# A change to a kernel

A Trainium2 kernel in Tile for eight cores. Each change is traced through the code before it is run; then its result is given, and at the end why.

## The inputs

From the reference program:

~~~python
D_MODEL = 1024
BATCH = 1
SEQ = 1024
DEPTH = 2
GRID_W = 64
CTX_LEN = 256
MLA_HEADS = 8
MLA_NOPE_DIM = 64
MLA_ROPE_DIM = 32
MLA_V_DIM = 64
MLA_Q_RANK = 256
MLA_KV_RANK = 128
MLA_QK_DIM = MLA_NOPE_DIM + MLA_ROPE_DIM
GDN_HEADS = 4
GDN_HEAD_DIM = 128
GDN_WIDTH = GDN_HEADS * GDN_HEAD_DIM
GDN_CONV = 5
GDN_CHUNK = 64
N_DIR = 2
D_MIX = MLA_HEADS * MLA_V_DIM + GDN_WIDTH
D_FF = 4 * D_MODEL
ROPE_THETA = 10000.0
NORM_EPS = 1e-6
Q_BLOCK = 128
IN_SIZES = (MLA_Q_RANK, MLA_KV_RANK, MLA_ROPE_DIM, 3 * GDN_WIDTH, GDN_WIDTH, N_DIR * GDN_HEADS, N_DIR * GDN_HEADS)
D_IN = MLA_Q_RANK + MLA_KV_RANK + MLA_ROPE_DIM + 4 * GDN_WIDTH + 2 * N_DIR * GDN_HEADS
kernel_name = "hybrid_mla_gdn_prefix_dit"
_drawn_inputs = setup_float32
def setup_float32(seed: int = 0) -> dict:
    key = jax.random.key(0)
    ks = jax.random.split(key, 24)
    f32 = jnp.float32
    L = DEPTH
    def nrm(k, shape, scale):
        return jax.random.normal(k, shape, f32) * scale
    def gain(k, shape):
        return 1.0 + 0.02 * jax.random.normal(k, shape, f32)
    dt = jnp.exp(jax.random.uniform(ks[14], (L, N_DIR, GDN_HEADS), f32, math.log(1e-3), math.log(1e-1)))
    return {
        "x": nrm(ks[0], (BATCH, SEQ, D_MODEL), 1.0),
        "c": nrm(ks[1], (BATCH, D_MODEL), 1.0),
        "ctx": nrm(ks[2], (BATCH, CTX_LEN, D_MODEL), 1.0),
        "c_ctx": nrm(ks[3], (D_MODEL,), 1.0),
        "w_ada": nrm(ks[4], (L, D_MODEL, 6 * D_MODEL), 0.5 * D_MODEL ** -0.5),
        "b_ada": nrm(ks[5], (L, 6 * D_MODEL), 0.01),
        "norm1_g": gain(ks[6], (L, D_MODEL)),
        "w_in": nrm(ks[7], (L, D_MODEL, D_IN), D_MODEL ** -0.5),
        "q_a_g": gain(ks[8], (L, MLA_Q_RANK)),
        "w_q_b": nrm(ks[9], (L, MLA_Q_RANK, MLA_HEADS * MLA_QK_DIM), MLA_Q_RANK ** -0.5),
        "kv_a_g": gain(ks[10], (L, MLA_KV_RANK)),
        "w_kv_b": nrm(ks[11], (L, MLA_KV_RANK, MLA_HEADS * (MLA_NOPE_DIM + MLA_V_DIM)), MLA_KV_RANK ** -0.5),
        "conv_w": nrm(ks[12], (L, GDN_CONV, 3 * GDN_WIDTH), GDN_CONV ** -0.5),
        "a_log": jnp.log(jax.random.uniform(ks[13], (L, N_DIR, GDN_HEADS), f32, 1.0, 16.0)),
        "dt_bias": dt + jnp.log(-jnp.expm1(-dt)),
        "gdn_norm_g": gain(ks[15], (L, GDN_HEAD_DIM)),
        "w_out": nrm(ks[16], (L, D_MIX, D_MODEL), D_MIX ** -0.5),
        "norm2_g": gain(ks[17], (L, D_MODEL)),
        "w_ff1": nrm(ks[18], (L, D_MODEL, D_FF), D_MODEL ** -0.5),
        "w_ff2": nrm(ks[19], (L, D_FF, D_MODEL), D_FF ** -0.5),
        "final_norm_g": gain(ks[20], (D_MODEL,)),
    }
def setup_float32(seed=0):
    import zlib
    import numpy as np
    out = dict(_drawn_inputs(seed))
    spreads = {}
    factors = {'ctx': 3.812,
     'c_ctx': 2.847,
     'norm1_g': 8.0,
     'q_a_g': 8.0,
     'kv_a_g': 8.0,
     'gdn_norm_g': 8.0,
     'norm2_g': 4.438,
     'final_norm_g': 2.942}
    for name, (base, spread) in spreads.items():
        noise = np.random.default_rng([zlib.crc32(name.encode()), seed]).standard_normal(out[name].shape)
        drawn = base * np.exp(spread * noise) if base else spread * noise
        out[name] = __import__('jax').numpy.asarray(drawn.astype(out[name].dtype))
    for name, factor in factors.items():
        out[name] = (out[name] * factor).astype(out[name].dtype)
    return out
def setup_inputs():
    return {k: jnp.asarray(v).astype(jnp.bfloat16) for k, v in setup_float32(0).items()}
~~~

## The kernel

This version passes the check below. Parts that the changes do not touch are left out, as marked.

~~~python
from concourse import mybir
import concourse.bass as bass
import numpy as np
from concourse.kernels.custom_comms.mesh import tile_mesh_allgather_device, tile_mesh_alltoall_device
BF = mybir.dt.bfloat16
F32 = mybir.dt.float32
F16 = mybir.dt.float16
AF = mybir.ActivationFunctionType
ALU = mybir.AluOpType
AX = mybir.AxisListType
G = [list(range(8))]
C8 = ("core_a", "core_b", "hbm")
EPS = 1e-6
NW = 9
SETLN = "natural_log_exp_and_others"
SETSI = "silu_and_others"
def input_shard_spec():
    return {
        "x": (None, C8, None),
        "ctx": (None, C8, None),
        "w_ada": (None, None, C8),
        "b_ada": (None, C8),
        "w_q_b": (None, None, C8),
        "w_kv_b": (None, None, C8),
    }
def _consts():
    i = np.arange(128)
    P, Q = i[:, None], i[None, :]
    f16 = [np.eye(128), 60000.0 * np.eye(128), -60000.0 * (P > Q)]
    for bs in (1, 2, 4, 8, 16, 32, 64):
        same = (P // (2 * bs)) == (Q // (2 * bs))
        f16.append(-1.0 * (same & ((P // bs) % 2 == 0) & ((Q // bs) % 2 == 1)))
    f16.append(-1.0 * (((P // 2) == (Q // 2)) & (P % 2 == 1) & (Q % 2 == 0)))
    c16 = np.concatenate([np.asarray(a, np.float16) for a in f16], axis=1)
    c32 = np.concatenate([(P <= Q).astype(np.float32), (P < 4).astype(np.float32), (P >= 4).astype(np.float32)], axis=1)
    dirs = np.tile(np.array([[1.0, 0.0]] * 4 + [[0.0, 1.0]] * 4, np.float32).reshape(1, 16), (128, 1))
    n = np.arange(1024)
    inv = (10000.0 ** (-np.arange(8, dtype=np.float32) / 8)).astype(np.float32)
    ang = np.concatenate([(n // 64)[:, None] * inv, (n % 64)[:, None] * inv], axis=1)
    cs, sn = np.cos(ang).T, np.sin(ang).T
    tab = np.concatenate([cs, cs, sn, sn], axis=0).astype(np.float32)
    return c16, c32, tab, dirs
def kernel(tc, ins, outs):
    nc = tc.nc
    V, A, T, GP, SY = nc.vector, nc.scalar, nc.tensor, nc.gpsimd, nc.sync
    c16_np, c32_np, tab_np, dir_np = _consts()
    c16_d = nc.inline_tensor(c16_np, name="cst16")
    c32_d = nc.inline_tensor(c32_np, name="cst32")
    tab_d = nc.inline_tensor(tab_np, name="ropetab")
    dir_d = nc.inline_tensor(dir_np, name="dirsel")
    tabq_d = nc.inline_tensor((tab_np * np.float32(96.0 ** -0.5)).astype(np.float16), name="ropetabq")
    fence = [None]
    NS = mybir.DependencyInfo(mybir.DependencyClass.NoSync, mybir.DependencyReason.DATA)
    tabops = []
    def to_table(name):
        f = A.preload_act_table_set(name)
        for o in tabops:
            tc.add_manual_dep(f.ins, o.ins.name, NS, reason="table order")
        tabops.clear()
        return f
    def act(out, in_, func, **kw):
        r = A.activation(out, in_, func, **kw)
        if func in (AF.Exp, AF.Ln) and fence[0] is not None:
            tc.add_manual_dep(r.ins, fence[0].ins.name, NS, reason="table order")
            tabops.append(r)
        return r
    with tc.sbuf_pool(name="sb", bufs=1) as P, tc.sbuf_pool(name="wp", bufs=NW) as WP, \
            tc.psum_pool(name="psA", bufs=4) as PA, tc.psum_pool(name="psB", bufs=4) as PB:
        def sb(shape, dt, name, tag=None):
            return P.tile(shape, dt, name=name, tag=tag or name)
        def psa(p, n, dt=F32):
            t = PA.tile([128, 512 if dt == F32 else 1024], dt, name="psa", tag="psa")
            return t[0:p, 0:n]
        def psb(p, n, dt=F32):
            t = PB.tile([128, 512 if dt == F32 else 1024], dt, name="psb", tag="psb")
            return t[0:p, 0:n]
        rowc = sb([28, 128], BF, "rowc")
        A.dma_start(out=rowc[0:8, :], in_=ins["c"][0].rearrange("(k p) -> k p", p=128))
        A.dma_start(out=rowc[8:16, :], in_=ins["c_ctx"][:].rearrange("(k p) -> k p", p=128))
        c16 = sb([128, 11 * 128], F16, "c16")
        A.dma_start(out=c16[:, 0:128], in_=c16_d[:, 0:128])
        A.dma_start(out=rowc[16:28, :], in_=ins["b_ada"][:, :].rearrange("l (k p) -> (l k) p", p=128))
        xl = sb([128, 1024], BF, "xl", "t_snd")
        SY.dma_start(out=xl[:], in_=ins["x"][0])
        xcx = sb([32, 1024], BF, "xcx", "t_osnd")
        SY.dma_start(out=xcx[:], in_=ins["ctx"][0])
        rows = sb([48, 128], BF, "rows")
        cvr = sb([120, 128], BF, "cvr")
        ald = sb([8, 2, 2], BF, "ald")
        c32 = sb([128, 130], F32, "c32")
        tabk = sb([64, 128], F32, "tabk")
        dirt = sb([128, 2], F32, "dirt")
        tabq = sb([64, 1024], F16, "tabq")
        wqs = sb([128, 2, 2, 128], BF, "wqs")
        wkvs = sb([128, 2, 128], BF, "wkvs")
        def wslot():
            return WP.tile([128, 4096], BF, name="w", tag="w")
        stream, gate = [], [None]
        SYNC = mybir.DependencyInfo(mybir.DependencyClass.Sync, mybir.DependencyReason.DATA)
        def wdma(out, in_):
            d = SY.dma_start(out=out, in_=in_)
            if len(stream) >= 3:
                tc.add_manual_dep(d.ins, stream[-3].ins.name, SYNC, reason="bounded prefetch")
            if gate[0] is not None:
                tc.add_manual_dep(d.ins, gate[0][0].ins.name, SYNC, reason="prefetch window")
                gate[0] = (gate[0][0], gate[0][1] - 1) if gate[0][1] > 1 else None
            stream.append(d)
        def load_cols(src, c0, n, extra=None, nsplit=2):
            w = wslot()
            v = w[:].rearrange("p (k c) -> p k c", k=8)
            kk = 8 // nsplit
            for q in range(nsplit):
                wdma(out=v[:, q * kk:(q + 1) * kk, 0:n],
                             in_=src[q * kk * 128:(q + 1) * kk * 128, c0:c0 + n].rearrange("(k p) c -> p k c", p=128))
            if extra is not None:
                e0, en = extra
                wdma(out=v[:, :, n:n + en], in_=src[:, e0:e0 + en].rearrange("(k p) c -> p k c", p=128))
            return v
        def load_ada(l):
            return [load_cols(ins["w_ada"][l], 0, 512), load_cols(ins["w_ada"][l], 512, 256)]
        def load_win(l, then=None):
            s = ins["w_in"][l]
            m = load_cols(s, 0, 416, extra=(2464, 16))
            if then is not None:
                then()
            r = [load_cols(s, 416 + 512 * i, 512) for i in range(3)]
            return r + [m, load_cols(s, 1952, 512)]
        def load_wout(l):
            return [load_cols(ins["w_out"][l], 512 * i, 512) for i in range(2)]
        def load_w1(l):
            return [load_cols(ins["w_ff1"][l], 512 * i, 512) for i in range(8)]
        def load_w2(l):
            r = []
            for i in range(8):
                w = wslot()
                v = w[:].rearrange("p (k c) -> p k c", k=4)
                for q in range(2):
                    wdma(out=v[:, 2 * q:2 * q + 2, :],
                                 in_=ins["w_ff2"][l][i * 512 + q * 256:i * 512 + (q + 1) * 256, :].rearrange("(k p) c -> p k c", p=128))
                r.append(v)
            return r
        wada = load_ada(0)
        GP.dma_start(out=rows[0:16, :], in_=ins["norm1_g"][:, :].rearrange("l (k p) -> (l k) p", p=128))
        GP.dma_start(out=rows[16:32, :], in_=ins["norm2_g"][:, :].rearrange("l (k p) -> (l k) p", p=128))
        GP.dma_start(out=rows[32:40, :], in_=ins["final_norm_g"][:].rearrange("(k p) -> k p", p=128))
        GP.dma_start(out=rows[40:44, :], in_=ins["q_a_g"][:, :].rearrange("l (k p) -> (l k) p", p=128))
        GP.dma_start(out=rows[44:46, :], in_=ins["kv_a_g"][:, :])
        GP.dma_start(out=rows[46:48, :], in_=ins["gdn_norm_g"][:, :])
        pidA = SY.partition_id()
        def small_loads():
            SY.dma_start(out=tabk[:], in_=tab_d[:, bass.ds(pidA * 128, 128)])
            SY.dma_start(out=dirt[:], in_=dir_d[:, bass.ds(pidA * 2, 2)])
            for l in range(2):
                qsrc = ins["w_q_b"][l].rearrange("(k p) c -> p k c", p=128)
                SY.dma_start(out=wqs[:, l, :, 0:32], in_=qsrc[:, :, 64:96])
                SY.dma_start(out=wqs[:, l, :, 32:48], in_=qsrc[:, :, 80:96])
                SY.dma_start(out=wqs[:, l, :, 48:64], in_=qsrc[:, :, 64:80])
                SY.dma_start(out=wqs[:, l, :, 64:128], in_=qsrc[:, :, 0:64])
                SY.dma_start(out=wkvs[:, l, 0:64], in_=ins["w_kv_b"][l][:, 64:128])
                SY.dma_start(out=wkvs[:, l, 64:128], in_=ins["w_kv_b"][l][:, 0:64])
            SY.dma_start(out=c32[:], in_=c32_d[:, :])
        win = load_win(0, small_loads)
        SY.dma_start(out=c16[:, 128:1408], in_=c16_d[:, 128:1408])
        SY.dma_start(out=tabq[:], in_=tabq_d[:, :])
        ident = c16[:, 0:128]
        bigI = c16[:, 128:256]
        negU = c16[:, 256:384]
        def negm(i):
            return c16[:, (3 + i) * 128:(4 + i) * 128]
        negL1 = c16[:, 10 * 128:11 * 128]
        Uf = c32[:, 0:128]
        dsel = c32[0:8, 128:130]
        idb = sb([128, 128], BF, "idb")
        V.tensor_copy(idb[:], ident)
        ones_b = sb([128, 128], BF, "ones_b")
        V.memset(ones_b[:], 1.0)
        ones1024 = sb([128, 128], BF, "ones1024")
        V.memset(ones1024[:], 1.0 / 1024)
        ones256 = sb([128, 128], BF, "ones256")
        V.memset(ones256[:], 1.0 / 256)
        ones128 = sb([128, 128], BF, "ones128")
        V.memset(ones128[:], 1.0 / 128)
        onesf = sb([128, 128], F32, "onesf")
        V.memset(onesf[:], 1.0)
        epst = sb([128, 1], F32, "epst")
        V.memset(epst[:], EPS)
# ... lines 187 to 194 left out
        A.dma_start(out=ald[:, :, 0], in_=ins["a_log"].rearrange("l d h -> (d h) l"))
        A.dma_start(out=ald[:, :, 1], in_=ins["dt_bias"].rearrange("l d h -> (d h) l"))
        A.dma_start(out=cvr[:], in_=ins["conv_w"][:, :, :].rearrange("l t (b p) -> (l t b) p", p=128))
# ... lines 198 to 200 left out
        def ada(l, w):
            ps = psa(128, 12).rearrange("p (m v) -> p m v", v=2)
            for m in range(6):
                wv = w[m // 4]
                mm = m % 4
                for k in range(8):
                    T.matmul(ps[:, m, :], lhsT=wv[:, k, mm * 128:(mm + 1) * 128], rhs=scT[:, :, k],
                             start=(k == 0), stop=(k == 7))
            my = sb([128, 6, 2], F32, "mymod%d" % l)
            V.tensor_tensor(my[:], ps, colc[:, 16 + 6 * l:22 + 6 * l].unsqueeze(2).to_broadcast([128, 6, 2]), ALU.add)
            tile_mesh_allgather_device(tc, mods[l][:].rearrange("p r m v -> p r (m v)"),
                                       my[:].rearrange("p m v -> p (m v)"), "R p f -> S p R f", replica_groups=G, stream="m")
# ... lines 213 to 231 left out
        Vt = sb([128, 10, 65], F16, "Vt")
        GP.memset(Vt[:, :, 64:65], 1.0)
        ebuf = sb([128, 10, 12, 8], F16, "ebuf")
        GP.memset(ebuf[:, 0, :, :], 0.0)
        GP.memset(ebuf[:, 9, :, :], 0.0)
        cvw = sb([128, 120], F32, "cvw")
        nexpa = sb([8, 2], F32, "nexpa")
        dtb = sb([8, 2], F32, "dtb")
        def late_consts():
            cv_ps = psa(128, 120, BF)
            T.transpose(cv_ps, cvr[:, :], idb[0:120, 0:120])
            V.tensor_copy(cvw[:], cv_ps)
            act(nexpa[:], ald[:, :, 0], AF.Exp)
            V.tensor_scalar(nexpa[:], nexpa[:], -1.0, None, ALU.mult)
            V.tensor_copy(dtb[:], ald[:, :, 1])
        def make_diag(l):
            diag = sb([128, 12, 5, 128], BF, "diag", "t_diag")
            for b in range(12):
                for t in range(5):
                    V.tensor_scalar(diag[:, b, t, :], ident, cvw[:, 60 * l + 12 * t + b:60 * l + 12 * t + b + 1], None, ALU.mult)
            return diag
        pidV = V.partition_id()
        pidP = GP.partition_id()
        pidS = A.partition_id()
        def rev(pid, i):
            return i + (pid // 4) * (7 - 2 * i)
        def modv(l, i, v):
            return mods[l][:].rearrange("p r m v -> p (r m) v")[:, 8 * i:8 * i + 8, v]
        def rstd_from(ps_ap, out):
            n = ps_ap.shape
            act(ps_ap, ps_ap, AF.Ln, bias=epst[:, 0:1])
            act(out, ps_ap, AF.Exp, scale=-0.5)
        def norm_mod(l, gcol, ish, isc, N, name):
            sq = sb([128, 8, 160], BF, "sq", "t_sq")
            ss = psa(128, N)
            for hlf in range(2):
                act(sq[:, 4 * hlf:4 * hlf + 4, 0:N], xT[:, 4 * hlf:4 * hlf + 4, 0:N], AF.Square)
                for k in range(4 * hlf, 4 * hlf + 4):
                    T.matmul(ss, lhsT=ones1024[:], rhs=sq[:, k, 0:N], start=(k == 0), stop=(k == 7))
            rstd_from(ss, ss)
            nv = 2 if N == 160 else 1
            am = sb([128, 2, 8], F32, "am")
            for v in range(nv):
                V.scalar_tensor_tensor(am[:, v, :], modv(l, isc, v), 1.0, gcol, ALU.add, ALU.mult)
            xr = sb([128, 8, 160], F32, "xr", "t_xr")
            h = sb([128, 8, 160], F16, "h", "t_h")
            for hlf in range(2):
                V.tensor_tensor(xr[:, 4 * hlf:4 * hlf + 4, 0:N], xT[:, 4 * hlf:4 * hlf + 4, 0:N],
                                ss.unsqueeze(1).to_broadcast([128, 4, N]), ALU.mult)
                for k in range(4 * hlf, 4 * hlf + 4):
                    if k % 2 == 0:
                        V.tensor_scalar(h[:, k, 0:128], xr[:, k, 0:128], am[:, 0, k:k + 1], modv(l, ish, 0)[:, k:k + 1], ALU.mult, ALU.add)
                    else:
                        A.activation(h[:, k, 0:128], xr[:, k, 0:128], AF.Identity, scale=am[:, 0, k:k + 1], bias=modv(l, ish, 0)[:, k:k + 1])
                    if nv == 2:
                        (GP if k % 2 == 0 else V).tensor_scalar(h[:, k, 128:160], xr[:, k, 128:160], am[:, 1, k:k + 1],
                                                                modv(l, ish, 1)[:, k:k + 1], ALU.mult, ALU.add)
            return h
        def mm8(out, wv, c0, n, h, N=160):
            for k in range(8):
                T.matmul(out, lhsT=wv[:, k, c0:c0 + n], rhs=h[:, k, 0:N], start=(k == 0), stop=(k == 7))
        def layer(l, win, diag):
# ... lines 294 to 296 left out
            if l == 1:
                GP.memset(qT[32:34, :], 0.0)
            h = norm_mod(l, cols[:, 8 * l:8 * l + 8], 0, 1, 160, "n1")
            V.tensor_scalar(wm[:, :, 432:448], wm[:, :, 400:416], -1.0, None, ALU.mult)
            V.tensor_copy(wm[:, :, 448:464], wm[:, :, 384:400])
            if l == 0:
                late_consts()
            lat = psb(128, 480).rearrange("p (b t) -> p b t", b=3)
            for b in range(3):
                mm8(lat[:, b, :], wm, b * 128, 128, h)
            lsq = sb([128, 3, 160], BF, "lsq")
            act(lsq[:], lat, AF.Square)
            abp = psb(8, 320).rearrange("p (b t) -> p b t", b=2)
            mm8(abp[:, 0, :], wm, 416, 8, h)
            mm8(abp[:, 1, :], wm, 424, 8, h)
            krp = psb(128, 320).rearrange("p (b t) -> p b t", b=2)
            mm8(krp[0:32, 0, :], wm, 384, 32, h)
            mm8(krp[32:64, 0, :], wm, 432, 32, h)
            lss = psb(128, 320).rearrange("p (b t) -> p b t", b=2)
            T.matmul(lss[:, 0, :], lhsT=ones256[:], rhs=lsq[:, 0, :], start=True, stop=False)
            T.matmul(lss[:, 0, :], lhsT=ones256[:], rhs=lsq[:, 1, :], start=False, stop=True)
            T.matmul(lss[:, 1, :], lhsT=ones128[:], rhs=lsq[:, 2, :], start=True, stop=True)
            gt = sb([8, 2, 160], F32, "gt")
# ... lines 320 to 336 left out
            kpr = sb([32, 8, 160], F16, "kpr")
            tile_mesh_allgather_device(tc, kpr[:], kps[:], "R p f -> S p R f", replica_groups=G, stream="m")
            ge = sb([8, 2, 160], F32, "ge")
            act(ge[:], gt[:], AF.Abs)
            act(ge[:], ge[:], AF.Exp, scale=-1.0)
            act(ge[:], ge[:], AF.Ln, bias=1.0)
            V.scalar_tensor_tensor(gt[:], gt[:], 0.0, ge[:], ALU.max, ALU.add)
            gbs = sb([8, 2, 2, 160], F32, "gbs", "t_cq")
            V.tensor_scalar(gbs[:, 0, 0, :], gt[:, 0, :], nexpa[:, l:l + 1], None, ALU.mult)
            act(gbs[:, 0, 1, :], gt[:, 1, :], AF.Exp, scale=-1.0)
            sfence = to_table(SETSI)
            V.tensor_copy(gbs[:, 1, :, 0:128], gbs[:, 0, :, 0:128][:, :, ::-1])
            V.tensor_copy(gbs[:, 1, :, 128:160], gbs[:, 0, :, 128:160][:, :, ::-1])
            gsel = sb([8, 2, 160], F32, "gsel")
            V.tensor_scalar(gsel[:], gbs[:, 0], dsel[:, 0:1], None, ALU.mult)
            V.scalar_tensor_tensor(gsel[:], gbs[:, 1], dsel[:, 1:2], gsel[:], ALU.mult, ALU.add)
            grc = sb([1, 8, 320], F32, "grc", "t_gbo")
            tile_mesh_alltoall_device(tc, grc[:], gsel[:].rearrange("p b t -> p (b t)"), "R (S a) f -> S a R f", replica_groups=G, stream="g")
            pb = sb([128, 12, 2, 132], F16, "pb", "t_pb")
            for q in range(4):
                ps = psa(128, 480).rearrange("p (b t) -> p b t", b=3)
                for bb in range(3):
                    b = 3 * q + bb
                    mm8(ps[:, bb, :], win[b // 4], (b % 4) * 128, 128, h)
                (V.tensor_copy if q % 2 == 0 else A.copy)(pb[:, 3 * q:3 * q + 3, 0, 2:130], ps[:, :, 0:128])
                (V.tensor_copy if q % 2 == 1 else A.copy)(pb[:, 3 * q:3 * q + 3, 1, 2:34], ps[:, :, 128:160])
            edg = sb([128, 12, 8], F16, "edg")
            GP.tensor_copy(edg[:, :, 0:4].rearrange("p b (r t) -> p b r t", r=2), pb[:, :, :, 2:4])
            GP.tensor_copy(edg[:, :, 4:6], pb[:, :, 0, 128:130])
            GP.tensor_copy(edg[:, :, 6:8], pb[:, :, 1, 32:34])
            tile_mesh_allgather_device(tc, ebuf[:, 1:9].rearrange("p r b e -> p r (b e)"),
                                       edg[:].rearrange("p b e -> p (b e)"), "R p f -> S p R f", replica_groups=G, stream="e")
            sz = sb([128, 4, 160], F16, "sz")
            def silu(out, in_):
                s = A.activation(out, in_, AF.Silu)
                tc.add_manual_dep(s.ins, sfence.ins.name, NS, reason="table order")
                tabops.append(s)
            for q in range(2):
                zp = psa(128, 320).rearrange("p (b t) -> p b t", b=2)
                for bb in range(2):
                    mm8(zp[:, bb, :], win[4], (2 * q + bb) * 128, 128, h)
                silu(sz[:, 2 * q:2 * q + 2, :], zp)
            if l == 0:
                diag = make_diag(0)
            cn = sb([1, 2, 8, 32], F32, "cn", "t_osnd")
            gv = grc[:].rearrange("o r (b t) -> o b r t", b=2)
            V.tensor_scalar(cn[:], gv[:, :, :, 128:160], dirt[0:1, 0:1], None, ALU.mult)
            for j in range(2):
                V.scalar_tensor_tensor(cn[:, j], gv[:, j, ::-1, 128:160], dirt[0:1, 1:2], cn[:, j], ALU.mult, ALU.add)
            gcp = psa(128, 20)
            for j in range(2):
                for s in range(8):
                    T.matmul(gcp[:, 8 * j + s:8 * j + s + 1], lhsT=grc[0:1, s, 160 * j:160 * j + 128], rhs=onesf[0:1, 0:1],
                             start=True, stop=True)
                for c in range(2):
                    T.matmul(gcp[:, 16 + 2 * j + c:17 + 2 * j + c], lhsT=cn[0:1, j, 4 * c:4 * c + 4, :].rearrange("o r t -> o (r t)"),
                             rhs=onesf[0:1, 0:1], start=True, stop=True)
            gcol = sb([128, 2, 10], F32, "gcol")
            gl8 = gcp[:, 0:16].rearrange("p (j s) -> p j s", j=2)
            V.tensor_scalar(gcol[:, :, 2:10], gl8, dirt[:, 0:1], None, ALU.mult)
            V.scalar_tensor_tensor(gcol[:, :, 2:10], gl8[:, :, ::-1], dirt[:, 1:2], gcol[:, :, 2:10], ALU.mult, ALU.add)
            V.tensor_copy(gcol[:, :, 0:2], gcp[:, 16:20].rearrange("p (j c) -> p j c", j=2))
            V.tensor_copy(pb[:, :, :, 0:2],
                          ebuf[:, bass.ds(pidV, 1), :, 4:8].rearrange("p a b (r t) -> p (a b) r t", r=2))
            V.tensor_copy(pb[:, :, 0, 130:132], ebuf[:, bass.ds(pidV + 2, 1), :, 0:2].rearrange("p a b t -> p (a b) t"))
            V.tensor_copy(pb[:, :, 1, 34:36], ebuf[:, bass.ds(pidV + 2, 1), :, 2:4].rearrange("p a b t -> p (a b) t"))
            cq = sb([128, 12, 164], F16, "cq", "t_cq")
            for q in range(4):
                ps = psa(128, 492).rearrange("p (b t) -> p b t", b=3)
                for bb in range(3):
                    b = 3 * q + bb
                    src = pb[:, b].rearrange("p r t -> p (r t)")
                    for t in range(5):
                        T.matmul(ps[:, bb, :], lhsT=diag[:, b, t, :], rhs=src[:, t:t + 164], start=(t == 0), stop=(t == 4))
                silu(cq[:, 3 * q:3 * q + 3, :], ps)
            fence[0] = to_table(SETLN)
# ... lines 413 to 432 left out
            def attention():
# ... lines 434 to 437 left out
                def tokview(b, piece):
                    if piece == 0:
                        return ag4[:, :, b, 128:160]
                    return ag4[:, 4 * (piece - 1):4 * piece, b, 0:128]
                PIECES = ((1, 256, 512), (2, 768, 512), (0, 0, 256))
# ... lines 443 to 531 left out
            steps = attention()
            def pump(n=1):
                for _ in range(n):
                    next(steps, None)
            def c3(ap):
                return ap.rearrange("p (c t) -> p c t", t=128)
            GRP = ((0, 4), (4, 4), (8, 2))
# ... lines 539 to 570 left out
            L = sb([128, 10, 128], F16, "L", "t_h")
            for (c0, n) in GRP:
                et = psa(128, n * 128, F16)
                for c in range(n):
                    T.transpose(c3(et)[:, c, :], E[:, c0 + c, :], ident)
                A.copy(L[:, c0:c0 + n], c3(et))
            pump(6)
            o3 = sb([128, 3, 1280], F16, "o3", "t_pb")
            for i in range(8):
                sP = rcv[:, bass.ds(rev(pidP, i), 1), :].rearrange("p a (j t) -> p (a j) t", j=3)
                GP.tensor_copy(o3[:, :, 32 * i:32 * i + 32], sP[:, :, 128:160])
                s = rcv[:, bass.ds(rev(pidV, i), 1), :].rearrange("p a (j t) -> p (a j) t", j=3)
                arrived = V.tensor_copy(o3[:, :, 256 + 128 * i:384 + 128 * i], s[:, :, 0:128])
            Xt = sb([128, 10, 128], F16, "Xt", "t_cq")
            k3t = sb([128, 3, 10, 128], F16, "k3t", "t_snd")
            kbg, ktl, vbt = k3t[:, 0], k3t[:, 1], k3t[:, 2]
            qd = sb([128, 10, 128], F16, "qd", "t_csq")
            for (c0, n) in ((2, 4), (6, 4), (0, 2)):
                for d0 in range(c0, c0 + n, 2):
                    kq = psa(128, 512).rearrange("p (c j t) -> p c j t", c=2, j=2)
                    for c in range(2):
                        cs = slice((d0 + c) * 128, (d0 + c + 1) * 128)
                        T.matmul(kq[:, c, :, :], lhsT=o3[:, 1, cs], rhs=o3[:, 0:2, cs], start=True, stop=True)
                    for c in range(2):
                        V.scalar_tensor_tensor(L[:, d0 + c], kq[:, c, 1, :], gcol[:, 1, d0 + c:d0 + c + 1],
                                               L[:, d0 + c], ALU.mult, ALU.mult)
                    V.tensor_tensor(dqk[:, d0:d0 + 2], kq[:, :, 0, :], E[:, d0:d0 + 2], ALU.mult)
                idn = ident.unsqueeze(1).to_broadcast([128, n, 128])
                V.tensor_tensor(Lm[:, c0:c0 + n], L[:, c0:c0 + n], negL1.unsqueeze(1).to_broadcast([128, n, 128]), ALU.mult)
                V.tensor_tensor(Xt[:, c0:c0 + n], Lm[:, c0:c0 + n], idn, ALU.add)
                xp_ = psa(128, n * 128)
                for c in range(n):
# ... lines 603 to 611 left out
            def tok_major(c0, n):
                kp = psa(128, n * 128, F16)
                vp = psa(128, n * 128, F16)
                for c in range(n):
                    cs = slice((c0 + c) * 128, (c0 + c + 1) * 128)
                    T.transpose(c3(kp)[:, c, :], o3[:, 1, cs], ident)
                    T.transpose(c3(vp)[:, c, :], o3[:, 2, cs], ident)
                for c in range(n):
                    A.activation(kbg[:, c0 + c], c3(kp)[:, c, :], AF.Identity, scale=bg[:, c0 + c:c0 + c + 1])
                    A.activation(ktl[:, c0 + c], c3(kp)[:, c, :], AF.Identity, scale=etl[:, c0 + c:c0 + c + 1])
                V.tensor_tensor(vbt[:, c0:c0 + n], c3(vp), gcol[:, 1, c0:c0 + n].unsqueeze(2).to_broadcast([128, n, 128]), ALU.mult)
            IGRP = ((2, 4), (6, 4), (0, 2))
            for li in range(1, 7):
                bs = 1 << li
                nb = 128 // (2 * bs)
                Y = Ys[li % 2]
                def half(t, c, s):
                    return t[:, c, :].rearrange("p (n s b) -> p n s b", s=2, b=bs)[:, :, s, :]
                def halves(t, c0, n, s):
                    return t[:, c0:c0 + n, :].rearrange("p c (n s b) -> p (c n) s b", s=2, b=bs)[:, :, s, :]
                mk = negm(li).rearrange("p (n s b) -> p n s b", s=2, b=bs)[:, :, 1, :]
                for (c0, n) in IGRP:
# ... lines 634 to 645 left out
                    if li < 6:
                        zt = psa(128, n * 64)
                        zt3 = zt.rearrange("p (c n b) -> p c n b", n=nb, b=bs)
                        for c in range(n):
                            T.matmul(zt3[:, c], lhsT=Y[:, c0 + c, :], rhs=half(Xt, c0 + c, 0), start=True, stop=False)
                            T.matmul(zt3[:, c], lhsT=ident, rhs=half(Xt, c0 + c, 0), start=False, stop=True)
                        A.copy(halves(Xt, c0, n, 0), zt.rearrange("p (c b) -> p c b", b=bs))
                        if li < 5:
                            GP.memset(halves(Y, c0, n, 1), 0.0)
                    pump(1)
                if li == 2:
                    tok_major(0, 2)
                elif li == 3:
                    tok_major(2, 4)
                elif li == 4:
                    tok_major(6, 4)
                elif li == 5 and l == 0:
                    ada(1, wada1)
            nwT = sb([128, 10, 128], F16, "nwT", "t_rn")
            for (c0, n) in GRP:
                wp_ = psa(128, n * 128)
                for c in range(n):
                    T.matmul(c3(wp_)[:, c, :], lhsT=kbg[:, c0 + c, :], rhs=X[:, c0 + c, :], start=True, stop=True)
                A.mul(nwT[:, c0:c0 + n], c3(wp_), -1.0)
            osnd = sb([128, 8, 160], F16, "osnd", "t_osnd")
            S16 = None
            for c in range(10):
                vp = psa(128, 128)
                T.matmul(vp, lhsT=X[:, c, :], rhs=vbt[:, c, :], start=True, stop=(c == 0))
                if c > 0:
                    T.matmul(vp, lhsT=nwT[:, c, :], rhs=S16[:], start=False, stop=True)
                vn = P.tile([128, 128], F16, name="vn", tag="vn", bufs=2)
                V.tensor_copy(vn[:], vp)
                need_o = c >= 2 or not last
                Sn = P.tile([128, 128], F16, name="S16", tag="S16", bufs=2)
                if c < 9:
                    sp = psa(128, 128)
                    T.matmul(sp, lhsT=ktl[:, c, :], rhs=vn[:], start=True, stop=True)
                    if c == 0:
                        V.tensor_copy(Sn[:], sp)
                    else:
                        V.scalar_tensor_tensor(Sn[:], S16[:], gl[:, c:c + 1], sp, ALU.mult, ALU.add)
                if need_o:
                    op = psa(128, 128)
                    if c > 0:
                        T.matmul(op, lhsT=S16[:], rhs=qd[:, c, :], start=True, stop=False)
                    T.matmul(op, lhsT=vn[:], rhs=dqk[:, c, :], start=(c == 0), stop=True)
                    sc = 128.0 ** -0.5
                    if c >= 2:
                        A.mul(osnd[:, bass.ds(rev(pidS, c - 2), 1), 0:128].rearrange("p a t -> p (a t)"), op, sc)
                    else:
                        for q in range(4):
                            A.mul(osnd[:, bass.ds(rev(pidS, 4 * c + q), 1), 128:160].rearrange("p a t -> p (a t)"),
                                  op[:, 32 * q:32 * q + 32], sc)
                S16 = Sn
                pump(1)
            pump(100)
            N = 128 if last else 160
            pst = sb([128, 4, 640], F32, "pst", "t_gbo")
            orc = pst[:, 0].bitcast(F16).rearrange("p (r t) -> p r t", r=8)
            mix = pst[:, 1].bitcast(F16).rearrange("p (r t) -> p r t", r=8)
# ... lines 707 to 719 left out
            def out_half(ks):
                for m in range(8):
                    for k in ks:
                        T.matmul(ob[m // 3][:, m % 3, :], lhsT=wout[m // 4][:, k, (m % 4) * 128:(m % 4) * 128 + 128], rhs=mix[:, k, 0:N],
                                 start=(k == 0 and m % 3 == 0), stop=(k == 7), skip_group_check=True)
# ... lines 725 to 737 left out
            def resid(m, ps, gi):
                V.scalar_tensor_tensor(xT[:, m, 0:128], ps[:, 0:128], modv(l, gi, 0)[:, m:m + 1], xT[:, m, 0:128], ALU.mult, ALU.add)
                if not last:
                    V.scalar_tensor_tensor(xT[:, m, 128:160], ps[:, 128:160], modv(l, gi, 1)[:, m:m + 1], xT[:, m, 128:160], ALU.mult, ALU.add)
# ... lines 742 to 745 left out
            ft = sb([128, 32, 160], BF, "ft", "t_big1")
            ntile = 3 if N == 160 else 4
            m = 0
            while m < 32:
                nn = min(ntile, 32 - m)
                ps = psa(128, nn * N).rearrange("p (b t) -> p b t", b=nn)
                for bb in range(nn):
                    mm8(ps[:, bb, :], w1[(m + bb) // 4], ((m + bb) % 4) * 128, 128, h2, N)
                rt = P.tile([128, 4, 160], F16, name="rt_", tag="rt_", bufs=2)
                A.activation(rt[:, 0:nn, 0:N], ps, AF.Relu)
                V.tensor_tensor(ft[:, m:m + nn, 0:N], rt[:, 0:nn, 0:N], rt[:, 0:nn, 0:N], ALU.mult)
                m += nn
            ndiag = make_diag(1) if l == 0 else None
            banks = [psb(128, 3 * N if b < 2 else 2 * N).rearrange("p (b t) -> p b t", t=N) for b in range(3)]
            for kt in range(32):
                for m in range(8):
                    T.matmul(banks[m // 3][:, m % 3, :], lhsT=w2[kt // 4][:, kt % 4, m * 128:(m + 1) * 128], rhs=ft[:, kt, 0:N],
                             start=(kt == 0 and m % 3 == 0), stop=(kt == 31), skip_group_check=True)
            for m in range(8):
                resid(m, banks[m // 3][:, m % 3, :], 5)
            return nxt, ndiag
        win1, diag1 = layer(0, win, None)
        layer(1, win1, diag1)
# ... lines 769 to 775 left out
        rstd_from(ss, fr[:])
        yb = sb([128, 8, 128], BF, "yb", "t_osnd")
        for k in range(8):
            V.scalar_tensor_tensor(yb[:, k, :], xT[:, k, 0:128], cols[:, 32 + k:33 + k], fr[:], ALU.mult, ALU.mult)
        yo = sb([128, 1024], BF, "yo", "t_snd")
        for hf in range(2):
            yp = psa(128, 512, BF).rearrange("p (k t) -> p k t", k=4)
            for k in range(4):
                T.transpose(yp[:, k, :], yb[:, 4 * hf + k, :], idb[:])
            A.copy(yo[:, 512 * hf:512 * hf + 512].rearrange("p (k t) -> p k t", k=4), yp)
        for hf in range(2):
            yall = sb([128, 8, 512], BF, "yall%d" % hf, "t_y%d" % hf)
            tile_mesh_allgather_device(tc, yall[:], yo[:, 512 * hf:512 * hf + 512], "R p f -> S p R f", replica_groups=G)
            (SY if hf == 0 else A).dma_start(
                out=outs[0][0, :, 512 * hf:512 * hf + 512].rearrange("(r p) f -> p r f", p=128), in_=yall[:])
~~~

## The check

Each version is built for the chip and then run in the instruction-level simulator with its race detector on. The run must end, and the outputs must be finite and agree with the reference within bounds. A version can fail by a data race, a semaphore race, a deadlock, NaN or inf, wrong values, a read of memory that it has not written, or a refusal by the build. The simulator fills memory that was never written with NaN and refuses most reads of bytes that still belong to an earlier tile. Tile gives a tile its slot at its first write; tiles of one tag take their slots in the order in which the code first writes them, while other ready work may be reordered; a deadlock over slots is found when the kernel is built.

## Change 1, to the kernel above

~~~diff
--- before.py
+++ after.py
@@ -32,21 +32,25 @@
         f16.append(-1.0 * (same & ((P // bs) % 2 == 0) & ((Q // bs) % 2 == 1)))
     f16.append(-1.0 * (((P // 2) == (Q // 2)) & (P % 2 == 1) & (Q % 2 == 0)))
     c16 = np.concatenate([np.asarray(a, np.float16) for a in f16], axis=1)
-    c32 = np.concatenate([(P <= Q).astype(np.float32), (P < 4).astype(np.float32), (P >= 4).astype(np.float32)], axis=1)
+    c32 = np.concatenate([(P <= Q).astype(np.float32), (P < 4).astype(np.float32), (P >= 4).astype(np.float32),
+                          np.eye(128, 8, dtype=np.float32)], axis=1)
+    sh = np.zeros((32, 224), np.float32)
+    sh[np.arange(32), 96 + np.arange(32)] = 1.0
     dirs = np.tile(np.array([[1.0, 0.0]] * 4 + [[0.0, 1.0]] * 4, np.float32).reshape(1, 16), (128, 1))
     n = np.arange(1024)
     inv = (10000.0 ** (-np.arange(8, dtype=np.float32) / 8)).astype(np.float32)
     ang = np.concatenate([(n // 64)[:, None] * inv, (n % 64)[:, None] * inv], axis=1)
     cs, sn = np.cos(ang).T, np.sin(ang).T
     tab = np.concatenate([cs, cs, sn, sn], axis=0).astype(np.float32)
-    return c16, c32, tab, dirs
+    return c16, c32, tab, dirs, sh
 def kernel(tc, ins, outs):
     nc = tc.nc
     V, A, T, GP, SY = nc.vector, nc.scalar, nc.tensor, nc.gpsimd, nc.sync
-    c16_np, c32_np, tab_np, dir_np = _consts()
+    c16_np, c32_np, tab_np, dir_np, sh_np = _consts()
     c16_d = nc.inline_tensor(c16_np, name="cst16")
     c32_d = nc.inline_tensor(c32_np, name="cst32")
     tab_d = nc.inline_tensor(tab_np, name="ropetab")
+    sh_d = nc.inline_tensor(sh_np, name="shiftid")
     dir_d = nc.inline_tensor(dir_np, name="dirsel")
     tabq_d = nc.inline_tensor((tab_np * np.float32(96.0 ** -0.5)).astype(np.float16), name="ropetabq")
     fence = [None]
@@ -87,7 +91,8 @@
         rows = sb([48, 128], BF, "rows")
         cvr = sb([120, 128], BF, "cvr")
         ald = sb([8, 2, 2], BF, "ald")
-        c32 = sb([128, 130], F32, "c32")
+        c32 = sb([128, 138], F32, "c32")
+        shf = sb([32, 224], F32, "shf")
         tabk = sb([64, 128], F32, "tabk")
         dirt = sb([128, 2], F32, "dirt")
         tabq = sb([64, 1024], F16, "tabq")
@@ -149,6 +154,9 @@
         pidA = SY.partition_id()
         def small_loads():
             SY.dma_start(out=tabk[:], in_=tab_d[:, bass.ds(pidA * 128, 128)])
+            SY.dma_start(out=c32[:], in_=c32_d[:, :])
+        def late_loads():
+            SY.dma_start(out=shf[:], in_=sh_d[:, :])
             SY.dma_start(out=dirt[:], in_=dir_d[:, bass.ds(pidA * 2, 2)])
             for l in range(2):
                 qsrc = ins["w_q_b"][l].rearrange("(k p) c -> p k c", p=128)
@@ -158,8 +166,8 @@
                 SY.dma_start(out=wqs[:, l, :, 64:128], in_=qsrc[:, :, 0:64])
                 SY.dma_start(out=wkvs[:, l, 0:64], in_=ins["w_kv_b"][l][:, 64:128])
                 SY.dma_start(out=wkvs[:, l, 64:128], in_=ins["w_kv_b"][l][:, 0:64])
-            SY.dma_start(out=c32[:], in_=c32_d[:, :])
         win = load_win(0, small_loads)
+        late_loads()
         SY.dma_start(out=c16[:, 128:1408], in_=c16_d[:, 128:1408])
         SY.dma_start(out=tabq[:], in_=tabq_d[:, :])
         ident = c16[:, 0:128]
@@ -170,6 +178,7 @@
         negL1 = c16[:, 10 * 128:11 * 128]
         Uf = c32[:, 0:128]
         dsel = c32[0:8, 128:130]
+        id8 = c32[0:8, 130:138]
         idb = sb([128, 128], BF, "idb")
         V.tensor_copy(idb[:], ident)
         ones_b = sb([128, 128], BF, "ones_b")
@@ -244,11 +253,12 @@
             act(nexpa[:], ald[:, :, 0], AF.Exp)
             V.tensor_scalar(nexpa[:], nexpa[:], -1.0, None, ALU.mult)
             V.tensor_copy(dtb[:], ald[:, :, 1])
-        def make_diag(l):
+        def make_diag(l, after):
             diag = sb([128, 12, 5, 128], BF, "diag", "t_diag")
             for b in range(12):
                 for t in range(5):
-                    V.tensor_scalar(diag[:, b, t, :], ident, cvw[:, 60 * l + 12 * t + b:60 * l + 12 * t + b + 1], None, ALU.mult)
+                    d = V.tensor_scalar(diag[:, b, t, :], ident, cvw[:, 60 * l + 12 * t + b:60 * l + 12 * t + b + 1], None, ALU.mult)
+                    tc.add_manual_dep(d.ins, after.ins.name, NS, reason="after the norm")
             return diag
         pidV = V.partition_id()
         pidP = GP.partition_id()
@@ -261,6 +271,7 @@
             n = ps_ap.shape
             act(ps_ap, ps_ap, AF.Ln, bias=epst[:, 0:1])
             act(out, ps_ap, AF.Exp, scale=-0.5)
+        hlast = [None]
         def norm_mod(l, gcol, ish, isc, N, name):
             sq = sb([128, 8, 160], BF, "sq", "t_sq")
             ss = psa(128, N)
@@ -280,7 +291,7 @@
                                 ss.unsqueeze(1).to_broadcast([128, 4, N]), ALU.mult)
                 for k in range(4 * hlf, 4 * hlf + 4):
                     if k % 2 == 0:
-                        V.tensor_scalar(h[:, k, 0:128], xr[:, k, 0:128], am[:, 0, k:k + 1], modv(l, ish, 0)[:, k:k + 1], ALU.mult, ALU.add)
+                        hlast[0] = V.tensor_scalar(h[:, k, 0:128], xr[:, k, 0:128], am[:, 0, k:k + 1], modv(l, ish, 0)[:, k:k + 1], ALU.mult, ALU.add)
                     else:
                         A.activation(h[:, k, 0:128], xr[:, k, 0:128], AF.Identity, scale=am[:, 0, k:k + 1], bias=modv(l, ish, 0)[:, k:k + 1])
                     if nv == 2:
@@ -301,6 +312,7 @@
             V.tensor_copy(wm[:, :, 448:464], wm[:, :, 384:400])
             if l == 0:
                 late_consts()
+                diag = make_diag(0, hlast[0])
             lat = psb(128, 480).rearrange("p (b t) -> p b t", b=3)
             for b in range(3):
                 mm8(lat[:, b, :], wm, b * 128, 128, h)
@@ -350,8 +362,15 @@
             gsel = sb([8, 2, 160], F32, "gsel")
             V.tensor_scalar(gsel[:], gbs[:, 0], dsel[:, 0:1], None, ALU.mult)
             V.scalar_tensor_tensor(gsel[:], gbs[:, 1], dsel[:, 1:2], gsel[:], ALU.mult, ALU.add)
-            grc = sb([1, 8, 320], F32, "grc", "t_gbo")
-            tile_mesh_alltoall_device(tc, grc[:], gsel[:].rearrange("p b t -> p (b t)"), "R (S a) f -> S a R f", replica_groups=G, stream="g")
+            gtp = psb(128, 32).rearrange("p (s j) -> p s j", j=4)
+            for j in range(2):
+                T.matmul(gtp[:, :, j], lhsT=gsel[:, j, 0:128], rhs=id8, start=True, stop=True)
+                T.matmul(gtp[0:32, :, 2 + j], lhsT=gsel[:, j, 128:160], rhs=id8, start=True, stop=True)
+            gsn = sb([128, 8, 4], F32, "gsn")
+            V.tensor_copy(gsn[:, :, 0:2], gtp[:, :, 0:2])
+            V.tensor_copy(gsn[0:32, :, 2:4], gtp[0:32, :, 2:4])
+            grv = sb([128, 8, 4], F32, "grv")
+            tile_mesh_alltoall_device(tc, grv[:], gsn[:], replica_groups=G, stream="g")
             pb = sb([128, 12, 2, 132], F16, "pb", "t_pb")
             for q in range(4):
                 ps = psa(128, 480).rearrange("p (b t) -> p b t", b=3)
@@ -376,26 +395,18 @@
                 for bb in range(2):
                     mm8(zp[:, bb, :], win[4], (2 * q + bb) * 128, 128, h)
                 silu(sz[:, 2 * q:2 * q + 2, :], zp)
-            if l == 0:
-                diag = make_diag(0)
-            cn = sb([1, 2, 8, 32], F32, "cn", "t_osnd")
-            gv = grc[:].rearrange("o r (b t) -> o b r t", b=2)
-            V.tensor_scalar(cn[:], gv[:, :, :, 128:160], dirt[0:1, 0:1], None, ALU.mult)
-            for j in range(2):
-                V.scalar_tensor_tensor(cn[:, j], gv[:, j, ::-1, 128:160], dirt[0:1, 1:2], cn[:, j], ALU.mult, ALU.add)
-            gcp = psa(128, 20)
-            for j in range(2):
-                for s in range(8):
-                    T.matmul(gcp[:, 8 * j + s:8 * j + s + 1], lhsT=grc[0:1, s, 160 * j:160 * j + 128], rhs=onesf[0:1, 0:1],
-                             start=True, stop=True)
-                for c in range(2):
-                    T.matmul(gcp[:, 16 + 2 * j + c:17 + 2 * j + c], lhsT=cn[0:1, j, 4 * c:4 * c + 4, :].rearrange("o r t -> o (r t)"),
-                             rhs=onesf[0:1, 0:1], start=True, stop=True)
             gcol = sb([128, 2, 10], F32, "gcol")
-            gl8 = gcp[:, 0:16].rearrange("p (j s) -> p j s", j=2)
-            V.tensor_scalar(gcol[:, :, 2:10], gl8, dirt[:, 0:1], None, ALU.mult)
-            V.scalar_tensor_tensor(gcol[:, :, 2:10], gl8[:, :, ::-1], dirt[:, 1:2], gcol[:, :, 2:10], ALU.mult, ALU.add)
-            V.tensor_copy(gcol[:, :, 0:2], gcp[:, 16:20].rearrange("p (j c) -> p j c", j=2))
+            gview = grv[:].rearrange("p s j -> p j s")
+            V.tensor_scalar(gcol[:, :, 2:10], gview[:, 0:2, :], dirt[:, 0:1], None, ALU.mult)
+            V.scalar_tensor_tensor(gcol[:, :, 2:10], gview[:, 0:2, ::-1], dirt[:, 1:2], gcol[:, :, 2:10], ALU.mult, ALU.add)
+            cn = sb([32, 2, 8], F32, "cn")
+            V.tensor_scalar(cn[:], gview[0:32, 2:4, :], dirt[0:32, 0:1], None, ALU.mult)
+            V.scalar_tensor_tensor(cn[:], gview[0:32, 2:4, ::-1], dirt[0:32, 1:2], cn[:], ALU.mult, ALU.add)
+            cn4 = cn[:].rearrange("p j (c q) -> p j c q", q=4)
+            gcp = psb(128, 4).rearrange("p (j c) -> p j c", j=2)
+            for q in range(4):
+                T.matmul(gcp, lhsT=shf[:, 96 - 32 * q:224 - 32 * q], rhs=cn4[:, :, :, q], start=(q == 0), stop=(q == 3))
+            V.tensor_copy(gcol[:, :, 0:2], gcp)
             V.tensor_copy(pb[:, :, :, 0:2],
                           ebuf[:, bass.ds(pidV, 1), :, 4:8].rearrange("p a b (r t) -> p (a b) r t", r=2))
             V.tensor_copy(pb[:, :, 0, 130:132], ebuf[:, bass.ds(pidV + 2, 1), :, 0:2].rearrange("p a b t -> p (a b) t"))
@@ -583,7 +594,8 @@
                 arrived = V.tensor_copy(o3[:, :, 256 + 128 * i:384 + 128 * i], s[:, :, 0:128])
             Xt = sb([128, 10, 128], F16, "Xt", "t_cq")
             k3t = sb([128, 3, 10, 128], F16, "k3t", "t_snd")
-            kbg, ktl, vbt = k3t[:, 0], k3t[:, 1], k3t[:, 2]
+            vbt, kbg, ktl = k3t[:, 0], k3t[:, 1], k3t[:, 2]
+            vk = k3t[:, 0:2]
             qd = sb([128, 10, 128], F16, "qd", "t_csq")
             for (c0, n) in ((2, 4), (6, 4), (0, 2)):
                 for d0 in range(c0, c0 + n, 2):
@@ -661,35 +673,43 @@
                     tok_major(6, 4)
                 elif li == 5 and l == 0:
                     ada(1, wada1)
-            nwT = sb([128, 10, 128], F16, "nwT", "t_rn")
+            UW = sb([128, 10, 2, 128], F16, "UW", "t_gbo")
+            nM = sb([128, 10, 128], F16, "nM", "t_rn")
+            Qp = E
+            for c0 in range(0, 10, 2):
+                up = psa(128, 512).rearrange("p (c j t) -> p c j t", c=2, j=2)
+                for c in range(2):
+                    T.matmul(up[:, c, :, :], lhsT=X[:, c0 + c, :], rhs=vk[:, :, c0 + c, :], start=True, stop=True)
+                (A.copy if c0 % 4 == 0 else V.tensor_copy)(UW[:, c0:c0 + 2], up)
+            pump(1)
             for (c0, n) in GRP:
-                wp_ = psa(128, n * 128)
+                mp_ = psa(128, n * 128)
+                qp_ = psa(128, n * 128)
                 for c in range(n):
-                    T.matmul(c3(wp_)[:, c, :], lhsT=kbg[:, c0 + c, :], rhs=X[:, c0 + c, :], start=True, stop=True)
-                A.mul(nwT[:, c0:c0 + n], c3(wp_), -1.0)
+                    T.matmul(c3(mp_)[:, c, :], lhsT=UW[:, c0 + c, 1, :], rhs=ktl[:, c0 + c, :], start=True, stop=True)
+                A.mul(nM[:, c0:c0 + n], c3(mp_), -1.0)
+                for c in range(n):
+                    T.matmul(c3(qp_)[:, c, :], lhsT=UW[:, c0 + c, 1, :], rhs=dqk[:, c0 + c, :], start=True, stop=True)
+                V.tensor_tensor(Qp[:, c0:c0 + n], qd[:, c0:c0 + n], c3(qp_), ALU.subtract)
+                pump(1)
             osnd = sb([128, 8, 160], F16, "osnd", "t_osnd")
             S16 = None
             for c in range(10):
-                vp = psa(128, 128)
-                T.matmul(vp, lhsT=X[:, c, :], rhs=vbt[:, c, :], start=True, stop=(c == 0))
-                if c > 0:
-                    T.matmul(vp, lhsT=nwT[:, c, :], rhs=S16[:], start=False, stop=True)
-                vn = P.tile([128, 128], F16, name="vn", tag="vn", bufs=2)
-                V.tensor_copy(vn[:], vp)
                 need_o = c >= 2 or not last
-                Sn = P.tile([128, 128], F16, name="S16", tag="S16", bufs=2)
+                Sn = P.tile([128, 128], F16, name="S16", tag="S16", bufs=3)
                 if c < 9:
                     sp = psa(128, 128)
-                    T.matmul(sp, lhsT=ktl[:, c, :], rhs=vn[:], start=True, stop=True)
+                    T.matmul(sp, lhsT=ktl[:, c, :], rhs=UW[:, c, 0, :], start=True, stop=(c == 0))
                     if c == 0:
                         V.tensor_copy(Sn[:], sp)
                     else:
+                        T.matmul(sp, lhsT=nM[:, c, :], rhs=S16[:], start=False, stop=True)
                         V.scalar_tensor_tensor(Sn[:], S16[:], gl[:, c:c + 1], sp, ALU.mult, ALU.add)
                 if need_o:
                     op = psa(128, 128)
+                    T.matmul(op, lhsT=UW[:, c, 0, :], rhs=dqk[:, c, :], start=True, stop=(c == 0))
                     if c > 0:
-                        T.matmul(op, lhsT=S16[:], rhs=qd[:, c, :], start=True, stop=False)
-                    T.matmul(op, lhsT=vn[:], rhs=dqk[:, c, :], start=(c == 0), stop=True)
+                        T.matmul(op, lhsT=S16[:], rhs=Qp[:, c, :], start=False, stop=True)
                     sc = 128.0 ** -0.5
                     if c >= 2:
                         A.mul(osnd[:, bass.ds(rev(pidS, c - 2), 1), 0:128].rearrange("p a t -> p (a t)"), op, sc)
@@ -755,7 +775,7 @@
                 A.activation(rt[:, 0:nn, 0:N], ps, AF.Relu)
                 V.tensor_tensor(ft[:, m:m + nn, 0:N], rt[:, 0:nn, 0:N], rt[:, 0:nn, 0:N], ALU.mult)
                 m += nn
-            ndiag = make_diag(1) if l == 0 else None
+            ndiag = make_diag(1, hlast[0]) if l == 0 else None
             banks = [psb(128, 3 * N if b < 2 else 2 * N).rearrange("p (b t) -> p b t", t=N) for b in range(3)]
             for kt in range(32):
                 for m in range(8):
@@ -785,6 +805,6 @@
             A.copy(yo[:, 512 * hf:512 * hf + 512].rearrange("p (k t) -> p k t", k=4), yp)
         for hf in range(2):
             yall = sb([128, 8, 512], BF, "yall%d" % hf, "t_y%d" % hf)
-            tile_mesh_allgather_device(tc, yall[:], yo[:, 512 * hf:512 * hf + 512], "R p f -> S p R f", replica_groups=G)
+            tile_mesh_allgather_device(tc, yall[:], yo[:, 512 * hf:512 * hf + 512], "R p f -> S p R f", replica_groups=G, stream="ma"[hf])
             (SY if hf == 0 else A).dma_start(
                 out=outs[0][0, :, 512 * hf:512 * hf + 512].rearrange("(r p) f -> p r f", p=128), in_=yall[:])
~~~

### Trace

1. The hunks in order.
 - Constants: `c32` grows to 138 columns with an 8-wide identity, and `sh` is a new 32x224 table with ones at (i, 96+i).
 - Loads: `c32` moves earlier; `dirt`, `wqs`, `wkvs` and the new `shf` go to `late_loads`, after the `win` loads.
 - `make_diag(l, after)`: each of 60 V writes gets a NoSync edge on the norm; layer 0's call moves up behind `late_consts`.
 - Gates: `grc` and its one-row alltoall become `gtp` (psb), `gsn`, `grv` [128,8,4] and an alltoall with the default spec.
 - `gcol`/`cn`/`gcp` are rebuilt from `grv` and `shf`.
 - `k3t` is reordered to v, kbg, ktl, with `vk` a view of the first two.
 - Scan: `vn` and `nwT` go; `UW` (tag t_gbo), `nM` (t_rn) and `Qp = E` arrive; S16 gets 3 buffers.
 - The final gathers take streams "m" and "a".

2. Loads. `id8 = c32[0:8, 130:138]` is inside 138 columns, and `eye(128, 8)` gives rows 0..7 an 8x8 identity. `shf` and `dirt` are written by DMA in `late_loads`, earlier in the code than their reads in `layer`, under the same tile names, so Tile orders them. The first weights are 2 wada plus 5 win tiles, 7 of NW=9 slots, so moving these loads behind `win` puts them behind no slot wait. Closed.

3. `make_diag(0, hlast[0])`. Does it precede `cvw`? `late_consts()` stands one line above and does `V.tensor_copy(cvw[:], cv_ps)`. `hlast[0]` is set at k=6, the last even k of the norm, before the call. For `make_diag(1, hlast[0])` it is norm2's instruction. All of these are on V, earlier in program order, and diag 1's tag waits for earlier work of layer 0, which needs nothing from diag 1. No cycle.

4. `gtp` matmuls. lhsT `gsel[:, j, 0:128]` is K=8, M=128; rhs is K=8, N=8; the output `gtp[:, :, j]` is 8 columns at step 4. The other output is `gtp[0:32, :, 2 + j]`, M=32. All are fp32 into one bank from partition 0. Each is `start=True, stop=True`. Does the second start damage the first? The Trainium skill's PSUM page says `first_mm` clears bits and leaves data, and no later matmul accumulates here. Values stay. Written bytes: columns 0 and 1 on 128 partitions, columns 2 and 3 on partitions 0..31 only.

5. `gsn` and the send. The writers are `V.tensor_copy(gsn[:, :, 0:2], gtp[:, :, 0:2])` and `V.tensor_copy(gsn[0:32, :, 2:4], gtp[0:32, :, 2:4])`. Who writes `gsn[32:128, :, 2:4]`? The tile is created on the line before, with its own tag, and no memset stands between it and the send. The next use is `tile_mesh_alltoall_device(tc, grv[:], gsn[:], ...)`, whose source is the whole tile. So 96 partitions x 8 destinations x 2 floats are read without ever having been written. With head s=0, partition 32 sends [v, v, unwritten, unwritten]; with s=7, partition 127 does the same; partition 31 sends four written values. Layer 1 rewrites the same part only, and the hole remains in both layers.

6. Does the hole reach arithmetic? Readers of `grv` are `gview[:, 0:2, :]` (columns 0, 1, all partitions) and `gview[0:32, 2:4, :]`. Neither touches partitions 32..127 of columns 2 and 3, so NaN does not reach `gcol`. The values would be right, yet the check also names a read of memory that was not written, and the transfer performs that read on every core. Finding: an unwritten read in the exchange, on every schedule.

7. Gate values otherwise. `gcol[:, j, 2+s]` takes core s, reversed for direction 1, as the removed `gl8` did. The default spec of the alltoall is not printed; with [128,8,4] on both sides the middle axis as peer fits. For q=0 the window is `shf[:, 96:224]`, a one at m=k; for q=3 it is `shf[:, 0:128]`, a one at m=96+k. So `gcp[32q+t, j, c] = cn[t, j, 4c+q]`, the old row order. Four matmuls accumulate in one group, started at q=0. Closed.

8. `vk`/`UW`. `X[:, c0+c, :]` against `vk[:, :, c0+c, :]` gives U in j=0 and W in j=1; 2x2x128 = 512 fp32, one bank. `tok_major` writes `vbt` and `kbg` under the renamed views for chunks 0..1, 2..5 and 6..9 after li 2, 3 and 4. All 10 are present. `UW` is 5120 B in a tag whose `pst` is 10240 B, so the slot does not grow; its last reads are in the scan, ahead of `pst` in the code.

9. Scan algebra. `nM` = -(W^T ktl) as [k', k]; with lhsT `nM` the product is -(ktl^T W)S, as needed for S. `Qp` = qd - W^T dqk as [k, t], matching S^T Qp. At c=0 the group is `stop=True` alone; at c=1 and 8 a second matmul ends it; at c=9 no state is made, and `op` reads the S16 of chunk 8. Values agree with the removed `vn` form.

10. `Qp = E`. Are old readers of E done? E feeds the L transposes and the `dqk` products, all earlier in the code, so Tile orders the overwrite after them. The line that tags E is left out; whether it shares t_rn or another reused tag cannot be settled from the printed lines.

11. PSUM slots: `mp_` and `qp_` are first written in code order and evacuated by A and V; `gtp` and `gcp` each leave by V copies. The attention lines pumped between are partly left out. Streams "m" and "a": what the default stream did and whether "a" is used elsewhere is not printed; nothing visible conflicts.

12. Weighing. The scan algebra and shift table hold. The hole in `gsn` is certain in layer 0, before convolution or scan, and no printed line fills it. The received hole is unused, so the only doubt is whether the transfer itself is refused. The forecast is a failure at the exchange by reading unwritten SBUF.

Verdict before the run: it reads memory that it has not written, or goes out of bounds (chance of passing: 30 in 100).

### Result

The version read memory that it had not written, or went out of bounds.

~~~text
concourse.bass_interp.WorkerFailure: Worker process crashed during simulation: 2 (exit code 1), 3 (exit code 1), 6 (exit code 1), 7 (exit code 1), 8 (exit code 1)
Worker 2 raised RuntimeError: Attempt to read data for sbuf tensor gsn_524 (id: 65) accessed memory that's partially uninitialized
(The other workers' errors are in this exception's `raised`, and on stderr.)
~~~

## Trying a fix

Step 5 found this fault. The message's tile `gsn_524` is `gsn`, whose partitions 32..127 in columns 2 and 3 have no writer before the alltoall sends `gsn[:]`; hence "partially uninitialized". A memset of the whole tile ahead of the two copies supplies those bytes in both layers.

~~~diff
--- before.py
+++ after.py
@@ -368,4 +368,5 @@
                 T.matmul(gtp[0:32, :, 2 + j], lhsT=gsel[:, j, 128:160], rhs=id8, start=True, stop=True)
             gsn = sb([128, 8, 4], F32, "gsn")
+            V.memset(gsn[:], 0.0)
             V.tensor_copy(gsn[:, :, 0:2], gtp[:, :, 0:2])
             V.tensor_copy(gsn[0:32, :, 2:4], gtp[0:32, :, 2:4])
~~~

The memset writes all 128 partitions of `gsn`, and the two V copies then overwrite the gate values, so the send reads only written bytes. The zeros in the hole are never read from `grv`. No tile or byte is added. What remains is what the crash hid, such as the default alltoall spec and the "a" stream. Those weigh moderately against an otherwise sound scan. Chance of passing: 77 in 100.

The patched version passed the check.

The run confirms that writing all of `gsn` before the send removes the refused read, and that the values agree; the patched version was not run on a chip. The patch keeps all of change 1. Since no reader of `grv` uses the bytes that it fills, it changes no result and only quiets the check. Its cost is one more V write, which also covers bytes that the two copies overwrite. No printed line shows another hole of this kind. The other hunks passed only together.

## Why change 1 failed

The rule that decides the case comes from the check: a send like this one may not read memory that was never written, even where the receiver ignores the value. Before the change, `V.tensor_scalar(gsel[:], ...)` wrote the whole tile ahead of its alltoall.

By the code, a chip would send stale bytes that nobody uses: the readers of `grv` are `gview[:, 0:2, :]`, `gview[:, 0:2, ::-1]`, `gview[0:32, 2:4, :]` and `gview[0:32, 2:4, ::-1]`. In the run shown only the simulator's read check objects; no chip run is shown.

The trace in hindsight. The forecast was right. Step 5 decided it, and step 6 showed the hole feeds no arithmetic. The doubt in step 12, "whether the transfer itself is refused", is settled by the message. Step 10 rested on the left-out line that tags E, step 11 on left-out stream uses, and step 7 on an unprinted default spec; the patched version, which keeps these lines, passed in the simulator.

To carry over. When a change packs pieces of different partition heights into one tile and sends the tile whole, compare the written rectangles with the sent shape, even if the receiver ignores the remainder.
